# A change to a kernel

A Trainium2 kernel in raw Bass. Each change is traced through the code before it is run; then its result is given, and at the end why.

## The inputs

From the reference program:

~~~python
D_MODEL = 1024
BATCH = 1
SEQ = 256
DEPTH = 2
N_MIXERS = 4
F32 = jnp.float32
ROPE_THETA = 10000.0
DEEPNORM_ALPHA = (2.0 * DEPTH) ** 0.25
DEEPNORM_BETA = (8.0 * DEPTH) ** -0.25
LN_EPS = 1e-5
NEG_INF = -1e30
D_FF = ((8 * D_MODEL + 3 * 256 - 1) // (3 * 256)) * 256
RWKV_HEAD_DIM = 64
RWKV_HEADS = D_MODEL // RWKV_HEAD_DIM
RWKV_LORA_DECAY = 64
RWKV_LORA_ICLR = 64
RWKV_LORA_GATE = 128
RWKV_GN_EPS = 64e-5
GDN_HEAD_DIM = 128
GDN_HEADS = D_MODEL // GDN_HEAD_DIM
GDN_CONV = 4
GDN_CHUNK = 64
GDN_QKV = 3 * GDN_HEADS * GDN_HEAD_DIM
GDN_PROJ = 4 * GDN_HEADS * GDN_HEAD_DIM + 2 * GDN_HEADS
DIFF_HEADS = 8
DIFF_HEAD_DIM = D_MODEL // (2 * DIFF_HEADS)
ATTN_Q_BLOCK = 128
SWA_HEAD_DIM = 64
SWA_Q_HEADS = D_MODEL // SWA_HEAD_DIM
SWA_KV_HEADS = SWA_Q_HEADS // 8
SWA_WINDOW = 128
SWA_QKV = (SWA_Q_HEADS + 2 * SWA_KV_HEADS) * SWA_HEAD_DIM
N_META = 16
BLOCK = 128
SSD_HEADS = 8
SSD_HEAD_DIM = 64
SSD_D = SSD_HEADS * SSD_HEAD_DIM
SSD_GROUPS = 2
SSD_STATE = 64
def setup_inputs(seed=0):
    out = dict(first_inputs(seed))
    for name, value in second_inputs(seed + 1).items():
        if name != "x":
            out[name + "_2"] = value
    return out
def setup_inputs(seed=0):
    import zlib
    import numpy as np
    out = dict(_drawn_inputs(seed))
    spreads = {}
    factors = {'rwkv_w1': 8.0,
     'rwkv_w2': 8.0,
     'rwkv_a0': 5.752,
     'rwkv_k_k': 4.178,
     'rwkv_gn_g': 8.0,
     'rwkv_gn_b': 8.0,
     'gdn_norm_g': 8.0,
     'conv_b_2': 6.205,
     'd_skip_2': 8.0,
     'ssd_norm_g_2': 7.804,
     'fox_f_b_2': 27.984,
     'mla_q_norm_g_2': 8.0,
     'mla_kv_norm_g_2': 8.0}
    for name, (base, spread) in spreads.items():
        noise = np.random.default_rng([zlib.crc32(name.encode()), seed]).standard_normal(out[name].shape)
        drawn = base * np.exp(spread * noise) if base else spread * noise
        out[name] = jnp.asarray(drawn.astype(out[name].dtype))
    for name, factor in factors.items():
        out[name] = (out[name] * factor).astype(out[name].dtype)
    return out
~~~

## The kernel

This version passes the check below. Parts that the changes do not touch are left out, as marked.

~~~python
from contextlib import ExitStack
import numpy as np
import concourse.bass as bass
from concourse import mybir
ALU = mybir.AluOpType
ACT = mybir.ActivationFunctionType
F32 = mybir.dt.float32
F32R = mybir.dt.float32r
AX_X = mybir.AxisListType.X
P = 128
D = 1024
DT = D // P
SEQ = 256
# ... lines 14 to 26 left out
BANKS = 8
# ... lines 28 to 126 left out
def constants():
# ... lines 128 to 150 left out
    add("hsel8", np.concatenate([np.repeat(np.arange(8)[None, :] == j, P, 0) for j in range(8)], 1))
# ... lines 152 to 158 left out
    add("sel12", np.concatenate([np.repeat(np.arange(12)[:, None] == h, P, 1) for h in range(12)], 1))
# ... lines 160 to 178 left out
class Counts:
    def __init__(self):
        self.sent, self.taken, self.last = {}, {}, None
    def sig(self, sem):
        self.sent[sem] = self.sent.get(sem, 0) + 1
        self.last = (sem, self.sent[sem])
        return sem
    def nth(self, sem, n=1):
        self.taken[sem] = self.taken.get(sem, 0) + n
        return self.taken[sem]
def first_and_second_block(nc, stream, ada, params, consts, xin, cin, meta, out):
# ... lines 190 to 194 left out
    nv, na, ng = nc.vector, nc.scalar, nc.gpsimd
    with ExitStack() as ctx:
        def sb(name, shape):
            return ctx.enter_context(nc.sbuf_tensor(name, shape, F32))
# ... lines 199 to 216 left out
        par = sb("par", [P, PC["_n"]])
        con = sb("con", [P, CC["_n"]])
        cond = sb("cond", [P, DT])
        one = sb("one", [P, 1])
        acc = sb("acc", [P, 2, D])
        mods = sb("mods", [P, DEPTH, 48])
# ... lines 223 to 228 stand in the diff
        TOK = sb("TOK", [P, 2, 3, P])
        AZ = sb("AZ", [P, 2, 2, P])
        PP = sb("PP", [P, 4, P])
        cols = sb("cols", [P, 64])
        TC = sb("TC", [P, 3, 24])[:, :, :]
        prob_even = sb("prob_even", [P, 3, TALL])[:, :, :]
        masks = prob_even.rearrange("p a t -> p (a t)")[:, 0:CC["_all"] - CC["_n"]]
        WL = sb("WL", [P, DT, 4])[:, :, :]
        bank = [ctx.enter_context(nc.psum_tensor(f"bank{b}", [P, 512], F32)) for b in range(BANKS)]
# ... lines 238 to 249 left out
        vstep, astep, pool_step = sem("vector_step"), sem("scalar_step"), sem("pool_step")
        full = {r: [sem(f"bank{b}_full_for_{r}") for b in range(BANKS)] for r in ("vector", "scalar")}
        full_for_vector, full_for_scalar = full["vector"], full["scalar"]
        free = {r: [sem(f"bank{b}_free_by_{r}") for b in range(BANKS)] for r in ("vector", "scalar")}
# ... lines 254 to 264 left out
        v2p, a2p = sem("vector_result_for_tensor"), sem("scalar_result_for_tensor")
        v2a, a2v = sem("vector_result_for_scalar"), sem("scalar_result_for_vector")
# ... lines 267 to 291 left out
        def tl(i, j, T=SEQ, t0=0):
            return arena[:, i, j, t0:t0 + T]
        def pc(name, j=0, rows=P, width=1):
            return par[0:rows, PC[name] + j:PC[name] + j + width]
        def cm(name, w=P, off=0, rows=P, r0=0):
            return con[r0:rows, CC[name] + off:CC[name] + off + w]
        ident = cm("ident")
# ... lines 299 to 335 left out
        GRAM_BANKS = ((2, 3), (6, 7))
# ... lines 337 to 398 left out
        def _(eng):
            pe = Counts()
            prev = [None] * BANKS
            at, owed, given_back = [0], [], [0]
            def freed(b):
                r = prev[b] or "vector"
                n = pe.nth(free[r][b], 1 if prev[b] else 0)
                prev[b] = None
                return free[r][b], n
            def mm(o, l, r, start=True, stop_=True, hold=False):
                ins = nc.tensor.matmul(o, l, r, start=start, stop=stop_, skip_group_check=True)
                if owed and not hold:
                    ins.then_inc(owed.pop(0), 1)
                return ins
            def transpose_to(o, x, rows=P, hold=False):
                ins = nc.tensor.transpose(o, x, con[0:rows, CC["ident"]:CC["ident"] + rows])
# ... lines 415 to 417 left out
            def closing(b, reader):
                prev[b] = reader
                return full[reader][b]
            def told(b, reader):
                return full[reader][b]
# ... lines 423 to 527 left out
            def norm(T):
# ... lines 529 to 533 left out
                mm(bank[4][:, 0:T], cm("mean"), tl(XAS, 7, T, t0), False, True, hold=True).then_inc(told(4, "vector"), 1)
                eng.wait_ge(squared, pe.nth(squared, 8))
                mm(bank[5][:, 0:T], cm("mean"), tl(9, 7, T), False, True, hold=True).then_inc(told(5, "vector"), 1)
# ... lines 537 to 576 left out
            def row_sums(src_slot, b, reader, sel, width, wait=None):
                eng.wait_ge(*freed(b))
                for j in range(DT):
                    m = mm(bank[b][0:width, 0:SEQ], cm(sel, width, width * j), tl(src_slot, j), j == 0,
                           j == 7, hold=j == 7)
                    if j == 7:
                        m.then_inc(told(b, reader), 1)
            def spread(rows, sel, nrows, banks, close=closing):
                for j in range(DT):
                    b = banks[j // 2]
                    if j % 2 == 0:
                        eng.wait_ge(*freed(b))
                    m = mm(bank[b][:, 256 * (j % 2):256 * (j % 2) + SEQ], cm(sel, P, P * j, nrows), rows,
# ... lines 590 to 595 stand in the diff
                for f in range(DT):
                    m = mm(bank[b][:, f:f + 1], acc[:, n % 2, P * f:P * f + P], one[:, :], True, True, hold=f == 7)
                    if f == 7:
                        m.then_inc(piece_summed, 1)
                prev[b] = "vector"
            def stream_slab(a):
# ... lines 602 to 614 left out
            def sum_rows(n):
# ... lines 616 to 622 left out
                prev[6], prev[7] = None, "vector"
# ... lines 624 to 627 left out
            B4 = [0, 1, 2, 3]
            project("rwkv_k", 0, 8, 8, L[0], SEQ, B4, "scalar", ready=lerp_ready)
# ... lines 630 to 632 left out
            for k in range(8):
# ... lines 634 to 636 left out
                if k == 7:
                    m.then_inc(told(4, "scalar"), 1)
            owed.append(lerp_used)
            eng.wait_ge(lerp_ready, pe.nth(lerp_ready, 8))
            for k in range(8):
                wk = ring[:, ((at[0] - 8 + k) // BLOCKS) % RING, (at[0] - 8 + k) % BLOCKS, :]
                m = mm(bank[5][64:128, 0:SEQ], wk[:, 64:128], L[0](k), k == 0, k == 7, hold=k == 7)
                if k == 7:
                    m.then_inc(told(5, "scalar"), 1)
            owed.append(lerp_used)
            eng.wait_ge(a2p, pe.nth(a2p, 2))
            for n in range(8):
# ... lines 649 to 651 left out
                mm(bank[b][:, 0:SEQ], wk[0:64, :], small[0:64, 0, 0:SEQ], True, True, hold=True).then_inc(closing(b, "scalar"), 1)
                eng.wait_ge(*freed(b + 1))
                mm(bank[b + 1][:, 0:SEQ], wk[64:128, :], small[64:128, 0, 0:SEQ], True, True, hold=True).then_inc(closing(b + 1, "scalar"), 1)
            project("rwkv_r", 0, 8, 8, L[1], SEQ, B4, "scalar", ready=lerp_ready)
            owed.append(lerp_used)
            sum_piece(FIRST, 6, later_piece)
            project("rwkv_v", 0, 8, 8, L[0], SEQ, B4, "scalar", ready=lerp_ready)
# ... lines 659 to 661 left out
            project("g2", 0, 8, 1, lambda k: small[:, 1, 0:SEQ], SEQ, B4, "scalar", final=True)
# ... lines 663 to 665 left out
            row_sums(9, 4, "vector", "hsel", 16)
            eng.wait_ge(v2p, pe.nth(v2p))
            row_sums(3, 5, "scalar", "hsel", 16)
            eng.wait_ge(v2p, pe.nth(v2p))
# ... lines 670 to 688 left out
            def grams(g, j):
                banks = GRAM_BANKS[g]
# ... lines 691 to 828 left out
            prev[4] = None
            for c in (1, 2):
# ... lines 831 to 833 left out
                for j in range(DT):
                    for e in range(2):
# ... lines 836 to 839 left out
                        if last:
                            m.then_inc(closing(c, "vector"), 1)
# ... lines 842 to 844 left out
            for j in range(DT):
                b = B4[j % 4]
                eng.wait_ge(*freed(b))
                if j >= 4:
                    eng.wait_ge(v2p, pe.nth(v2p))
                for c in (1, 2, 3):
                    for e in range(2):
# ... lines 852 to 855 left out
                        if last:
                            m.then_inc(told(b, "vector"), 1)
            sum_rows(len(PIECES) - 2)
            eng.wait_ge(v2p, pe.nth(v2p, 4))
            row_sums(5, 4, "scalar", "hsel", 16)
# ... lines 861 to 863 left out
            spread(small[:, 0, 0:SEQ], "hselT", P, B4, told)
            eng.wait_ge(a2p, pe.nth(a2p))
            row_sums(3, 5, "vector", "hsel", 16)
# ... lines 867 to 869 left out
            eng.wait_ge(v2p, pe.nth(v2p))
            spread(small[:, 2, 0:SEQ], "hselT", P, B4)
            spread(small[:, 1, 0:SEQ], "hselT", P, B4)
            eng.wait_ge(v2p, pe.nth(v2p))
# ... lines 874 to 878 left out
            first_four("gdn", [("gdn_in", 0, n) for n in range(4)], SEQ, [told(b, "vector") for b in B4])
            prev[0:4] = ["scalar"] * 4
# ... lines 881 to 883 left out
            for k in range(8):
                c = slice(16 * k, 16 * k + 8)
                by_parts(bank[4][0:8, 0:SEQ], w_high[:, c], w_low[:, c], input_high("gdn", k, SEQ),
                         input_rest(k, SEQ), k == 0, k == 7, told(4, "scalar"))
            for k in range(8):
                c = slice(16 * k + 8, 16 * k + 16)
                by_parts(bank[5][0:8, 0:SEQ], w_high[:, c], w_low[:, c], input_high("gdn", k, SEQ),
                         input_rest(k, SEQ), k == 0, k == 7, told(5, "scalar"))
            project_by_parts("gdn", "gdn_in", 0, 20, SEQ, B4, "vector", n0=4, freed_by="scalar")
# ... lines 893 to 903 stand in the diff
                                 hold=n == 5)
                if n == 5:
                    m.then_inc(told(4, "vector"), 1)
            eng.wait_ge(v2p, pe.nth(v2p))
            gc, beta = arena[:, 9, 4, 0:SEQ], arena[:, 9, 0, 0:SEQ]
            def chunk_rows(row, cc):
# ... lines 910 to 912 left out
            def token_forms(p, hb):
                b = (4, 6, 7, 5)[hb]
                eng.wait_ge(*freed(b))
                for n, (s, c) in enumerate(((4, 0), (4, 1), (5, 0), (5, 1))):
                    m = transpose_to(bank[b][:, P * n:P * n + P], tl(s, 4 * p + hb)[:, P * c:P * c + P], hold=n == 3)
                    if n == 3:
                        m.then_inc(closing(b, "scalar"), 1)
            for p in range(2):
                for b in range(BANKS):
                    eng.wait_ge(*freed(b))
                mm(of_units(4), ident, mask64("later64").unsqueeze(1).to_broadcast([P, 8, 64]), True, False)
                for hb in range(4):
                    for cc in range(2):
                        last = hb == 3 and cc
                        m = mm(bank[4][half_rows(cc), P * hb:P * hb + P].rearrange("p (c f) -> p c f", c=2),
                               cm("sel12", 64, P * (4 * p + hb)), chunk_rows(gc, cc), False, True, hold=last)
                        if last:
                            m.then_inc(told(4, "scalar"), 1)
                for g in range(2):
                    for u in range(4):
                        h, tau = 4 * p + 2 * g + u // 2, u % 2
                        for cc in range(2):
# ... lines 935 to 938 left out
                            if last:
                                m.then_inc(told(2 + g, "vector"), 1)
                for hb in range(4):
                    for cc in range(2):
                        last = hb == 3 and cc
                        m = mm(bank[5][half_rows(cc), P * hb:P * hb + P].rearrange("p (c f) -> p c f", c=2),
                               cm("sel12", 64, P * (4 * p + hb)), chunk_rows(beta, cc), True, True, hold=last)
                        if last:
                            m.then_inc(closing(5, "vector"), 1)
                for hb in range(4):
                    b = 6 + hb // 2
                    m = mm(bank[b][:, SEQ * (hb % 2):SEQ * (hb % 2) + SEQ], cm("sel12", P, P * (4 * p + hb)), gc, True, True,
                           hold=hb % 2)
                    if hb % 2:
                        m.then_inc(told(b, "scalar"), 1)
# ... lines 954 to 969 left out
                for g in range(2):
                    b = 4 + g
                    for u in range(4):
                        for cc in range(2):
# ... lines 974 to 976 left out
                            if last:
                                m.then_inc(told(b, "vector"), 1)
                for g in range(2):
                    for u in range(4):
                        for cc in range(2):
# ... lines 982 to 984 left out
                            if last:
                                m.then_inc(told(6 + cc, "scalar"), 1)
                for c in range(4):
                    tau, cc = c // 2, c % 2
                    rows, ts = half_rows(cc), slice(64 * c, 64 * c + 64)
                    if c:
# ... lines 991 to 993 left out
                        for hb in range(4):
                            m = mm(bank[0][rows, P * hb:P * hb + P], DKEY[:, cc, hb, tau], DSTATE[:, hb], True, True,
                                   hold=hb == 3)
                            if hb == 3:
                                m.then_inc(told(0, "vector"), 1)
# ... lines 999 to 1005 left out
                    if c < 3:
                        for hb in range(4):
                            m = mm(bank[2][:, P * hb:P * hb + P], DTOK[rows, 2, hb, tau], DNEW[rows, hb, tau], True, True,
                                   hold=hb == 3)
                            if hb == 3:
                                m.then_inc(told(2, "vector"), 1)
                    for hb in range(4):
                        m = mm(bank[1][:, 64 * hb:64 * hb + 64], DNEW[rows, hb, tau],
                               GRAM[rows, hb // 2, hb % 2, tau, 0, 64:P], c == 0, True, hold=hb == 3)
# ... lines 1015 to 1024 stand in the diff
            norm(SEQ)
            T = TALL
            UA = lambda k: tl(US, k, T)
            QT = ((0, 128), (128, 128), (256, 16))
            def by_packed(o, lhs, rhs, hold):
                for i, (s0, sn) in enumerate(QT):
                    m = mm(o[:, s0:T], lhs(i, sn), rhs[0:sn, PK[i]:PK[i] + T - s0], i == 0, i == 2, hold=hold and i == 2)
                return m
            def mixer(l):
                first_four("mixer", [("mix_in", l, n) for n in range(4)], T, [told(b, "vector") for b in B4])
                prev[0:4] = ["scalar"] * 4
                eng.wait_ge(*freed(4))
                w_high, w_low = split_block(("dtf", l, 0, 0))
                for k in range(8):
                    c = slice(12 * k, 12 * k + 12)
                    by_parts(bank[4][0:12, 0:T], w_high[:, c], w_low[:, c], input_high("mixer", k, T),
                             input_rest(k, T), k == 0, k == 7, told(4, "scalar"))
                project_by_parts("mixer", "mix_in", l, 2, T, B4, "vector", n0=4, freed_by="scalar")
                project_by_parts("mixer", "mix_in", l, 13, T, B4, "scalar", n0=6)
# ... lines 1044 to 1047 left out
                for k in range(2):
                    m = mm(bank[4][:, 0:T], cm("ones"), tl(6, k, T), k == 0, k == 1, hold=k)
                    if k:
                        m.then_inc(told(4, "vector"), 1)
                mm(bank[5][:, 0:T], cm("ones"), tl(6, 2, T), True, True, hold=True).then_inc(told(5, "vector"), 1)
                project_by_parts("mixer", "kr", l, 1, T, [7], "vector", n0=1)
                left(-(-at[0] // BLOCKS))
                eng.wait_ge(v2p, pe.nth(v2p))
# ... lines 1056 to 1058 left out
                eng.wait_ge(v2p, pe.nth(v2p))
                eng.wait_ge(*freed(6))
                for i, (s0, sn) in enumerate(QT):
                    for n, row in enumerate((4, 5)):
# ... lines 1063 to 1065 left out
                        if i == 2 and n:
                            m.then_inc(told(6, "vector"), 1)
                eng.wait_ge(a2p, pe.nth(a2p))
                eng.wait_ge(v2p, pe.nth(v2p))
                for i, (s0, sn) in enumerate(QT):
                    b = (2, 3, 6)[i]
                    eng.wait_ge(*freed(b))
                    for j in range(4):
                        m = transpose_to(bank[b][0:sn, P * j:P * j + P], tl(2, j, T)[:, s0:s0 + sn], hold=j == 3)
                        if j == 3:
                            m.then_inc(closing(b, "vector"), 1)
                for i, (s0, sn) in enumerate(QT):
                    b = (7, 0, 1)[i]
                    eng.wait_ge(*freed(b))
                    for n, (s, j) in enumerate(((4, 2), (4, 3), (5, 2), (5, 3))):
                        m = transpose_to(bank[b][0:sn, P * n:P * n + P], tl(s, j, T)[:, s0:s0 + sn], hold=n == 3)
                        if n == 3:
                            m.then_inc(closing(b, "scalar"), 1)
                for g in range(2):
                    for i, (s0, sn) in enumerate(QT):
# ... lines 1086 to 1090 left out
                        if i != 1:
                            m.then_inc(closing(b, "vector"), 1)
# ... lines 1093 to 1196 left out
        def _(eng):
# ... lines 1198 to 1280 left out
            B4 = [0, 1, 2, 3]
# ... lines 1282 to 1315 left out
            act(slot(5)[:, :, 0:SEQ], slot(5)[:, :, 0:SEQ], ACT.Exp, scale=-DECAY_SCALE).then_inc(a.sig(a2v), 1)
            act(slot(9)[:, :, 0:SEQ], slot(9)[:, :, 0:SEQ], ACT.Exp, scale=DECAY_SCALE).then_inc(a.sig(a2v), 1)
            piece_rows(FIRST + PROJECTION_PIECES)
            for i in range(DT // 2):
                for g in range(2):
                    for tau in range(2):
                        b = 4 + tau
                        eng.wait_ge(full_for_scalar[b], a.nth(full_for_scalar[b]))
                        act(TOKENS[g][:, tau], bank[b][:, 0:384].rearrange("p (n f) -> p n f", n=3), ACT.Copy).then_inc(a.sig(astep), 1)
                        act(SIDES[g][:, tau, :, 0:64], bank[b][:, 384:512].rearrange("p (n f) -> p n f", n=2), ACT.Copy).then_inc(a.sig(free["scalar"][b]), 1)
# ... lines 1326 to 1339 left out
                for g in range(2):
                    for cc in (1, 0):
# ... lines 1342 to 1344 left out
                        act(halves(5), bank[b][:, 0:256].rearrange("p (c q f) -> p c q f", c=2, q=2)[:, :, 1], ACT.Copy).then_inc(a.sig(astep), 1)
                        if cc:
                            act(tl(2, j)[:, 64:P], bank[b][:, 256:320], ACT.Copy).then_inc(a.sig(free["scalar"][b]), 1)
                        else:
                            act(halves(2), bank[b][:, 256:512].rearrange("p (c h f) -> p c h f", c=2, h=2)[:, :, 0], ACT.Copy).then_inc(a.sig(a2v if j == DT - 1 else free["scalar"][b]), 1)
# ... lines 1350 to 1352 left out
            eng.wait_ge(v2a, a.nth(v2a, 4))
            act(slot(3)[:, :, 0:SEQ], slot(5)[:, :, 0:SEQ], ACT.Square).then_inc(a.sig(a2p), 1)
            eng.wait_ge(v2a, a.nth(v2a))
            act(small[0:16, 2, 0:SEQ], small[0:16, 2, 0:SEQ], ACT.Sqrt).then_inc(a.sig(a2v), 1)
# ... lines 1357 to 1363 left out
            eng.wait_ge(v2a, a.nth(v2a))
            def soft(r, T, alog):
                act(rows8(2, T, r), rows8(1, T, r), ACT.Abs).then_inc(a.sig(astep), 1)
                eng.wait_ge(*a.last)
                act(cols[0:r, 48:49], pc(alog, rows=r), ACT.Exp).then_inc(a.sig(astep), 1)
                act(rows8(2, T, r), rows8(2, T, r), ACT.Exp, scale=-1.0).then_inc(a.sig(a2v), 1)
            for n in range(24):
                b = n % 4
                if n == 3:
                    eng.wait_ge(full_for_scalar[4], a.nth(full_for_scalar[4]))
                    act(rows8(0), bank[4][0:8, 0:SEQ], ACT.Sigmoid).then_inc(a.sig(astep), 1)
                    eng.wait_ge(full_for_scalar[5], a.nth(full_for_scalar[5]))
                    act(rows8(1), bank[5][0:8, 0:SEQ], ACT.Identity, bias=pc("gdn_dtb", rows=8)).then_inc(a.sig(astep), 1)
                    eng.wait_ge(*a.last)
                    soft(8, SEQ, "gdn_alog")
                eng.wait_ge(v2a, a.nth(v2a))
                act(tl((2, 4, 5)[n // 8], n % 8), XX[:, b].rearrange("p a f -> p (a f)"), ACT.Silu).then_inc(a.sig(free["scalar"][b]), 1)
# ... lines 1381 to 1383 left out
            act(slot(8)[:, :, 0:SEQ], slot(2)[:, :, 0:SEQ], ACT.Square).then_inc(a.sig(astep), 1)
            act(slot(3)[:, :, 0:SEQ], slot(4)[:, :, 0:SEQ], ACT.Square).then_inc(a.sig(a2p), 1)
            for n in range(24, 32):
                b = n % 4
                eng.wait_ge(full_for_scalar[b], a.nth(full_for_scalar[b]))
                act(tl(6, n - 24), bank[b][:, 0:SEQ], ACT.Silu).then_inc(a.sig(free["scalar"][b]), 1)
# ... lines 1390 to 1397 stand in the diff
                    bias=rows8(4)[:, 64 * c + 63:64 * c + 64]).then_inc(a.sig(a2p if c == 3 else astep), 1)
            eng.wait_ge(ebeta_ready, 1)
            act(ebeta, cols[:, 16:32], ACT.Exp, scale=-1.0).then_inc(a.sig(a2v), 1)
            for p in range(2):
                eng.wait_ge(full_for_scalar[4], a.nth(full_for_scalar[4]))
                for u in range(8):
                    hb, tau = u // 2, u % 2
                    col = 16 + 8 * tau + 4 * p + hb
                    act(DECAY[:, hb // 2, u % 4], bank[4][:, 64 * u:64 * u + 64], ACT.Exp, bias=cols[:, col:col + 1]).then_inc(a.sig(decay_ready if u == 7 else astep), 1)
                for q in range(2):
                    eng.wait_ge(full_for_scalar[6 + q], a.nth(full_for_scalar[6 + q]))
                    act(GROW[:, 2 * q:2 * q + 2], bank[6 + q][:, :].rearrange("p (n f) -> p n f", n=2), ACT.Exp).then_inc(a.sig(grow_ready if q else astep), 1)
# ... lines 1410 to 1413 left out
                for hb in range(4):
                    b, h = (4, 6, 7, 5)[hb], 4 * p + hb
                    eng.wait_ge(full_for_scalar[b], a.nth(full_for_scalar[b]))
                    for tau in range(2):
                        by = lambda at: at[:, 8 * tau + h:8 * tau + h + 1]
                        act(DTOK[:, 1, hb, tau], bank[b][:, P * tau:P * tau + P], ACT.Copy, scale=by(ebeta)).then_inc(a.sig(astep), 1)
                        act(DTOK[:, 2, hb, tau], bank[b][:, P * tau:P * tau + P], ACT.Copy, scale=by(cols[:, 32:48])).then_inc(a.sig(astep), 1)
                    for tau in range(2):
                        act(DTOK[:, 0, hb, tau], bank[b][:, 256 + P * tau:256 + P * tau + P], ACT.Copy,
                            scale=cols[:, 8 * tau + h:8 * tau + h + 1]).then_inc(a.sig(free["scalar"][b] if tau else astep), 1)
                for cc in (0, 1):
                    eng.wait_ge(full_for_scalar[6 + cc], a.nth(full_for_scalar[6 + cc]))
                    act(DKEY[:, cc], bank[6 + cc][:, :].rearrange("p (h c f) -> p h c f", h=4, c=2), ACT.Copy).then_inc(a.sig(key_ready), 1)
                for c in range(4):
                    eng.wait_ge(full_for_scalar[1], a.nth(full_for_scalar[1]))
                    act(arena[:, 7, 4 * p:4 * p + 4, 64 * c:64 * c + 64], bank[1][:, 0:256].rearrange("p (h f) -> p h f", h=4), ACT.Copy).then_inc(a.sig(free["scalar"][1]), 1)
# ... lines 1430 to 1436 stand in the diff
            act(input_parts["ffn"][:, :, 0:META], arena[:, US, :, 0:META], ACT.Copy).then_inc(a.sig(a2g), 1)
            norm(SEQ, next_highs(3)), norm_out(3, SEQ)
            T = TALL
            QT = ((0, 128), (128, 128), (256, 16))
            def mixer(l):
                weights_high(STAGE_AT[4 + 3 * l] + 2)
                eng.wait_ge(v2a, a.nth(v2a))
                for n in range(6):
                    b = n % 4
                    if n == 3:
                        eng.wait_ge(full_for_scalar[4], a.nth(full_for_scalar[4]))
                        act(rows8(1, T, 12), bank[4][0:12, 0:T], ACT.Identity, bias=cols[0:12, 50:51], scale=cm("sign12", 1, 0, 12)).then_inc(a.sig(astep), 1)
                        eng.wait_ge(*a.last)
                        soft(12, T, f"alog{l}")
                    eng.wait_ge(v2a, a.nth(v2a))
                    act(tl(2, n, T), tl(3, 4 + b, T), ACT.Silu, bias=pc(f"conv_b{l}", n)).then_inc(a.sig(free["scalar"][b]), 1)
                    if n % 2 == 0:
                        weights_high(STAGE_AT[4 + 3 * l] + HIGHS + n // 2)
                for n in range(13):
# ... lines 1456 to 1458 left out
                    if n < 4:
                        act(tl(3, n, T), src, ACT.Silu).then_inc(a.sig(free["scalar"][b]), 1)
                    elif n < 6:
                        for e in range(2):
                            act(tl(7, 2 * (n - 4) + e, T), src, ACT.Copy, scale=cm("half_fox", 1, e)).then_inc(a.sig(free["scalar"][b] if e else astep), 1)
                    elif n < 10:
                        act(tl(4, n - 6, T), src, ACT.Copy).then_inc(a.sig(free["scalar"][b]), 1)
                    else:
                        act(tl(4, n - 6, T), src, ACT.Copy).then_inc(a.sig(free["scalar"][b]), 1)
# ... lines 1468 to 1471 left out
                eng.wait_ge(v2a, a.nth(v2a))
                act(small[:, 0:2, 0:T], small[:, 0:2, 0:T], ACT.Sqrt).then_inc(a.sig(a2v), 1)
                for n in range(2):
                    eng.wait_ge(full_for_scalar[n], a.nth(full_for_scalar[n]))
                    for e in range(2):
                        act(tl(7, 4 + 2 * n + e, T), bank[n][:, 0:T], ACT.Copy, scale=cm("half_mla", 1, e)).then_inc(a.sig(free["scalar"][n] if e else astep), 1)
                for n in range(4):
                    b = (0, 1, 4, 5)[n]
                    eng.wait_ge(full_for_scalar[b], a.nth(full_for_scalar[b]))
                    act(tl(5, n, T), bank[b][:, 0:T], ACT.Copy).then_inc(a.sig(free["scalar"][b] if n < 3 else a2p), 1)
                for i, (s0, sn) in enumerate(QT):
                    b = (7, 0, 1)[i]
                    eng.wait_ge(full_for_scalar[b], a.nth(full_for_scalar[b]))
                    act(FV[0:sn, i], bank[b][0:sn, 0:256], ACT.Copy).then_inc(a.sig(astep), 1)
                    act(MV[0:sn, i], bank[b][0:sn, 256:512], ACT.Copy).then_inc(a.sig(free["scalar"][b]), 1)
# ... lines 1487 to 1489 left out
                def exps(h):
                    for i, (q0, qn) in enumerate(QT):
                        x = prob(h)[0:qn, i, 0:q0 + qn]
                        eng.wait_ge(logits_masked, a.nth(logits_masked))
                        act(x, x, ACT.Exp, scale=-1.0, bias=least(h, i, qn), accum_out=total(h, i, qn)).then_inc(a.sig(a2v), 1)
# ... lines 1495 to 1498 left out
                def attended(p):
                    b = 6 + p % 2
                    eng.wait_ge(full_for_scalar[b], a.nth(full_for_scalar[b]))
                    act(tl(US, 4 + p, T), bank[b][:, 0:T], ACT.Copy).then_inc(a.sig(free["scalar"][b]), 1)
# ... lines 1503 to 1541 left out
        def _(eng):
# ... lines 1543 to 1732 left out
            S = lambda i: slot(i)[:, :, 0:SEQ]
# ... lines 1734 to 1749 left out
            def two(s, q, T=SEQ):
                return arena[:, s, 2 * q:2 * q + 2, 0:T]
            def pair(b, w_=512):
                return bank[b][:, 0:w_].rearrange("p (n f) -> p n f", n=2)
# ... lines 1754 to 1846 left out
            nv.tensor_scalar(small[0:16, 2, 0:SEQ], bank[5][0:16, 0:SEQ], 1.0 / 64, 64e-5, ALU.mult, ALU.add).then_inc(v.sig(v2a), 1)
            eng.wait_ge(a2v, v.nth(a2v))
            nv.reciprocal(small[0:16, 2, 0:SEQ], small[0:16, 2, 0:SEQ]).then_inc(v.sig(v2p), 1)
            modulation(len(PIECES) - 1, 7)
            for q in range(4):
                eng.wait_ge(full_for_vector[q], v.nth(full_for_vector[q]))
                nv.tensor_tensor(two(5, q), two(5, q), pair(q), ALU.mult).then_inc(v.sig(free["vector"][q]), 1)
            eng.wait_ge(*v.last)
            for j in range(DT):
                nv.tensor_scalar(tl(5, j), tl(5, j), pc("gn_g", j), pc("gn_b", j), ALU.mult, ALU.add).then_inc(v.sig(vstep), 1)
            for q in range(4):
                eng.wait_ge(full_for_vector[q], v.nth(full_for_vector[q]))
                nv.tensor_tensor(two(3, q), two(8, q), pair(q), ALU.mult).then_inc(v.sig(free["vector"][q]), 1)
            eng.wait_ge(*v.last)
            nv.tensor_tensor(S(5), S(5), S(3), ALU.add).then_inc(v.sig(vstep), 1)
            eng.wait_ge(*v.last)
            nv.tensor_tensor(S(5), S(5), arena[:, US, :, META:TALL], ALU.mult).then_inc(v.sig(v2p), 1)
# ... lines 1864 to 1875 left out
            norm(1, SEQ, v2a)
            def softplus(r, T):
                R = lambda n: arena[0:r, 9, n, 0:T]
                eng.wait_ge(a2v, v.nth(a2v))
                nv.tensor_scalar(R(3), R(2), 2.0, None, ALU.add).then_inc(v.sig(vstep), 1)
                eng.wait_ge(*v.last)
                nv.reciprocal(R(3), R(3)).then_inc(v.sig(vstep), 1)
# ... lines 1883 to 1896 left out
            def convolve(n, b, dst, T, weights, stride):
                eng.wait_ge(full_for_vector[b], v.nth(full_for_vector[b]))
                tap = lambda t: pc(weights, stride * t + n)
                nv.tensor_scalar(dst, bank[b][:, 0:T], tap(3), None, ALU.mult).then_inc(v.sig(vstep), 1)
                for s in (1, 2, 3):
                    eng.wait_ge(*v.last)
                    nv.scalar_tensor_tensor(out=dst[:, s:T], in0=bank[b][:, 0:T - s], scalar=tap(3 - s),
                                                 in1=dst[:, s:T], op0=ALU.mult, op1=ALU.add).then_inc(v.sig(v2a if s == 3 else vstep), 1)
# ... lines 1905 to 1913 left out
            eng.wait_ge(*v.last)
            nv.memset(arena[:, 9, 0], 0.0).then_inc(v.sig(vstep), 1)
            nv.memset(arena[:, 9, 4], 0.0).then_inc(v.sig(vstep), 1)
            nv.memset(small[:, 1:3], 0.0).then_inc(v.sig(vstep), 1)
            eng.wait_ge(*v.last)
            for n in range(24):
# ... lines 1920 to 1934 stand in the diff
                    nv.tensor_tensor(two(s, q), two(s, q), pair(q), ALU.mult).then_inc(v.sig(free["vector"][q]), 1)
            eng.wait_ge(full_for_vector[4], v.nth(full_for_vector[4]))
            nv.tensor_copy(cols[:, 0:16], bank[4][:, 0:16]).then_inc(v.sig(vstep), 1)
            nv.tensor_scalar(cols[:, 16:32], bank[4][:, 16:32], -1.0, None, ALU.mult).then_inc(v.sig(ebeta_ready), 1)
            nv.tensor_copy(cols[:, 32:48], bank[4][:, 32:48]).then_inc(v.sig(v2p), 1)
            eng.wait_ge(a2v, v.nth(a2v))
            nv.tensor_tensor(ebeta, ebeta, cols[:, 0:16], ALU.mult).then_inc(v.sig(ebeta_ready), 1)
            for p in range(2):
                eng.wait_ge(decay_ready, v.nth(decay_ready))
                for g in range(2):
# ... lines 1945 to 1953 left out
                    nv.scalar_tensor_tensor(out=mine[:, :, 0:64], in0=LRAW[:, g], scalar=-1.0,
                                            in1=bank[5][:, 256 * g:256 * g + 256].rearrange("p (u f) -> p u f", u=4),
                                            op0=ALU.mult, op1=ALU.mult).then_inc(v.sig(free["vector"][5] if g else vstep), 1)
# ... lines 1957 to 1974 left out
                for c in range(4):
# ... lines 1976 to 1982 left out
                    eng.wait_ge(full_for_vector[2], v.nth(full_for_vector[2]))
                    if c == 0:
                        nv.tensor_copy(DSTATE, bank[2][:, :].rearrange("p (h f) -> p h f", h=4)).then_inc(v.sig(delta_state), 1)
                        continue
                    for hb in range(4):
                        nv.scalar_tensor_tensor(out=DSTATE[:, hb], in0=DSTATE[:, hb], scalar=GROW[:, hb, 64 * c + 63:64 * c + 64],
# ... lines 1989 to 2002 stand in the diff
            residual(SEQ, lambda j: mod1[:, 1, 40 + j:41 + j])
            norm(3, SEQ)
            T = TALL
            QT = ((0, 128), (128, 128), (256, 16))
            def mixer(l):
                eng.wait_ge(*v.last)
                nv.memset(arena[:, 9, 5:7, :], 0.0).then_inc(v.sig(vstep), 1)
                eng.wait_ge(*v.last)
                nv.tensor_tensor(cols[0:12, 50:51], pc(f"dtb{l}", rows=12), cm("sign12", 1, 0, 12), ALU.mult).then_inc(v.sig(v2a), 1)
                R = lambda n: arena[0:12, 9, n, 0:T]
                for n in range(6):
                    convolve(n, n % 4, tl(3, 4 + n % 4, T), T, f"conv_w{l}", 6)
                    if n == 5:
# ... lines 2016 to 2019 left out
                        nv.tensor_tensor_scan(R(5), cm("ones", 1, 0, 12).to_broadcast([12, T]), R(6), 0.0,
# ... lines 2021 to 2024 left out
                nv.tensor_tensor(tl(4, 7, T), bank[6][:, 0:T], cm("cos", T), ALU.mult).then_inc(v.sig(free["vector"][6]), 1)
# ... lines 2026 to 2029 left out
                nv.tensor_scalar(small[:, 1, 0:T], bank[5][:, 0:T], 1.0 / 128, EPS_LN, ALU.mult, ALU.add).then_inc(v.sig(v2a), 1)
                eng.wait_ge(a2v, v.nth(a2v))
                nv.reciprocal(small[:, 0:2, 0:T], small[:, 0:2, 0:T]).then_inc(v.sig(vstep), 1)
                eng.wait_ge(*v.last)
                for k in range(3):
                    nv.scalar_tensor_tensor(out=tl(4, 4 + k, T), in0=tl(4, 4 + k, T),
                                                 scalar=pc(f"mlaq{l}", k) if k < 2 else pc(f"mlakv{l}"),
                                                 in1=small[:, k // 2, 0:T], op0=ALU.mult, op1=ALU.mult).then_inc(v.sig(v2p if k == 2 else vstep), 1)
                eng.wait_ge(full_for_vector[7], v.nth(full_for_vector[7]))
                nv.tensor_tensor(tl(8, 6, T), bank[7][:, 0:T], cm("sin", T), ALU.mult).then_inc(v.sig(free["vector"][7]), 1)
                eng.wait_ge(*v.last)
                eng.wait_ge(*cosines)
                nv.tensor_tensor(tl(4, 7, T), tl(4, 7, T), tl(8, 6, T), ALU.add).then_inc(v.sig(v2p), 1)
                eng.wait_ge(*v.last)
                eng.wait_ge(full_for_vector[2], v.nth(full_for_vector[2]))
                nv.tensor_tensor(tl(8, 6, T), bank[2][:, 0:T], cm("cos", T), ALU.mult).then_inc(v.sig(free["vector"][2]), 1)
                eng.wait_ge(full_for_vector[3], v.nth(full_for_vector[3]))
                nv.tensor_tensor(tl(8, 7, T), bank[3][:, 0:T], cm("sin", T), ALU.mult).then_inc(v.sig(free["vector"][3]), 1)
# ... lines 2048 to 2055 left out
                for i, (s0, sn) in enumerate(QT):
                    nv.tensor_copy(TC[0:sn, i, 0:12], bank[6][0:sn, 24 * i:24 * i + 12]).then_inc(v.sig(vstep), 1)
                    nv.tensor_scalar(TC[0:sn, i, 12:24], bank[6][0:sn, 24 * i + 12:24 * i + 24], -1.0, None, ALU.mult).then_inc(v.sig(v2p if i == 2 else vstep), 1)
                eng.wait_ge(*v.last)
                for i, (s0, sn) in enumerate(QT):
                    b = (2, 3, 6)[i]
                    eng.wait_ge(full_for_vector[b], v.nth(full_for_vector[b]))
                    nv.tensor_tensor(XD[0:sn, i].rearrange("p (h f) -> p h f", h=8),
                                          bank[b][0:sn, :].rearrange("p (h f) -> p h f", h=8),
                                          TC[0:sn, i, 0:8].unsqueeze(2).to_broadcast([sn, 8, 64]), ALU.mult).then_inc(v.sig(free["vector"][b]), 1)
                for g in range(2):
                    for i, (s0, sn) in enumerate(QT):
# ... lines 2068 to 2070 left out
                        nv.tensor_tensor(CB[0:sn, g, PK[i]:PK[i] + T - s0], bank[b][0:sn, o:o + T - s0],
                                         cm("until_packed", T - s0, PK[i], sn), ALU.mult).then_inc(v.sig(free["vector"][b] if i != 1 else vstep), 1)
# ... lines 2073 to 2312 left out
~~~

## The check

Each version is built for the chip and then run in the instruction-level simulator with its race detector on. The run must end, and the outputs must be finite and agree with the reference within bounds. A version can fail by a data race, a semaphore race, a deadlock, NaN or inf, wrong values, a read of memory that it has not written, or a refusal by the build. The simulator fills memory that was never written with NaN and refuses most reads of bytes that still belong to an earlier tile. The race detector takes semaphore waits and drains, with what follows from them, as order. Queue order serves between TensorE's matmuls and transposes, except in the row-tile case below; on another engine it does not order a compute instruction's write after an earlier compute instruction's read, whatever the distance. It also counts as data races, when nothing orders them, two engines on one PSUM bank and 32-partition quadrant, reads included; two matmuls from different row tiles of one tiling mode into one bank and quadrant; and two Pool instructions in which different Q7 cores both read or both write the same 16 partitions, the cores being counted from each operand's start partition. A wait on an engine's compute instruction covers its earlier compute instructions. Most reads of SBUF or PSUM bytes last written under another tensor's name are refused, padding included.

## Change 1, to the kernel above

~~~diff
--- before.py
+++ after.py
@@ -223,6 +223,7 @@
         mod1 = sb("mod1", [P, DEPTH, 48])
         lnc = sb("lnc", [P, 10, 4, DT])
         small = sb("small", [P, 3, TALL])
+        head_scale = sb("head_scale", [P, 2, DT, 2])
         silu_t = sb("silu_t", [P, 2, TALL])
         XX = sb("XX", [P, 4, 2, P])
         ZZ = sb("ZZ", [P, 4, P])
@@ -590,6 +591,24 @@
                            True, True, hold=j % 2)
                     if j % 2:
                         m.then_inc(close(b, "vector"), 1)
+            def token_sums(src_slot, b):
+                eng.wait_ge(*freed(b))
+                for h in range(DT):
+                    for c in range(2):
+                        m = mm(bank[b][:, 2 * h + c:2 * h + c + 1], tl(src_slot, h)[:, P * c:P * c + P], one[:, :],
+                               True, True, hold=h == 7 and c)
+                m.then_inc(told(b, "vector"), 1)
+            def spread_scale(i, banks):
+                for h in range(DT):
+                    b = banks[h // 2]
+                    if h % 2 == 0:
+                        eng.wait_ge(*freed(b))
+                    for c in range(2):
+                        o = SEQ * (h % 2) + P * c
+                        m = mm(bank[b][:, o:o + P], head_scale[:, i, h, c:c + 1].to_broadcast([P, P]), ident,
+                               True, True, hold=h % 2 and c)
+                    if h % 2:
+                        m.then_inc(closing(b, "vector"), 1)
             def sum_piece(n, b, ready):
                 eng.wait_ge(ready, pe.nth(ready))
                 eng.wait_ge(*freed(b))
@@ -893,11 +912,12 @@
             project_by_parts("gdn", "gdn_in", 0, 8, SEQ, B4, "scalar", n0=24)
             left(-(-at[0] // BLOCKS))
             eng.wait_ge(a2p, pe.nth(a2p))
-            row_sums(8, 4, "vector", "hsel8", 8)
-            row_sums(3, 5, "vector", "hsel8", 8)
+            token_sums(8, 4)
+            token_sums(3, 5)
             eng.wait_ge(v2p, pe.nth(v2p))
-            spread(small[:, 2, 0:SEQ], "sel12", P, B4)
-            spread(small[:, 1, 0:SEQ], "sel12", P, B4)
+            spread_scale(0, B4)
+            eng.wait_ge(v2p, pe.nth(v2p))
+            spread_scale(1, B4)
             eng.wait_ge(a2p, pe.nth(a2p))
             for n, (row, c) in enumerate(((0, 0), (0, 1), (4, 0), (4, 1), (5, 0), (5, 1))):
                 m = transpose_to(bank[4][:, 8 * n:8 * n + 8], arena[0:8, 9, row, P * c:P * c + P], rows=8,
@@ -1015,10 +1035,11 @@
                         if hb == 3:
                             m.then_inc(closing(1, "scalar"), 1)
             eng.wait_ge(a2p, pe.nth(a2p))
-            row_sums(8, 5, "vector", "hsel8", 8)
+            token_sums(8, 5)
             eng.wait_ge(v2p, pe.nth(v2p))
-            spread(small[:, 2, 0:SEQ], "sel12", P, B4)
-            eng.wait_ge(v2p, pe.nth(v2p))
+            spread_scale(0, B4)
+            prev[0:4] = [None] * 4
+            eng.wait_ge(v2p, pe.nth(v2p, 4))
             out_projection("gdn_out", 0, 8, lambda k: tl(7, k), SEQ)
             norm(SEQ)
             ffn("ffn_in", "ffn_in", "ffn_out", 1, SEQ, FT)
@@ -1390,8 +1411,9 @@
                 if n % 2 == 0 and HIGHS + n // 2 < STAGE_SLABS["gdn"]:
                     weights_high(STAGE_AT[1] + HIGHS + n // 2)
             eng.wait_ge(v2a, a.nth(v2a))
-            act(small[0:8, 2, 0:SEQ], small[0:8, 2, 0:SEQ], ACT.Sqrt).then_inc(a.sig(astep), 1)
-            act(small[0:8, 1, 0:SEQ], small[0:8, 1, 0:SEQ], ACT.Sqrt).then_inc(a.sig(a2v), 1)
+            act(head_scale[:, 0], head_scale[:, 0], ACT.Sqrt).then_inc(a.sig(a2v), 1)
+            eng.wait_ge(v2a, a.nth(v2a))
+            act(head_scale[:, 1], head_scale[:, 1], ACT.Sqrt).then_inc(a.sig(a2v), 1)
             for c in range(4):
                 t = slice(64 * c, 64 * c + 64)
                 act(rows8(5)[:, t], rows8(4)[:, t], ACT.Exp, scale=-1.0,
@@ -1430,7 +1452,7 @@
             eng.wait_ge(*a.last)
             act(slot(8)[:, :, 0:SEQ], slot(7)[:, :, 0:SEQ], ACT.Square).then_inc(a.sig(a2p), 1)
             eng.wait_ge(v2a, a.nth(v2a))
-            act(small[0:8, 2, 0:SEQ], small[0:8, 2, 0:SEQ], ACT.Sqrt).then_inc(a.sig(a2v), 1)
+            act(head_scale[:, 0], head_scale[:, 0], ACT.Sqrt).then_inc(a.sig(a2v), 1)
             first_highs(2)
             norm(SEQ), norm_out(2, SEQ)
             ffn(2, SEQ)
@@ -1920,15 +1942,16 @@
                 convolve(n, n % 4, XX[:, n % 4].rearrange("p a f -> p (a f)"), SEQ, "gdn_conv", 24)
                 if n == 5:
                     decay_rows()
-            eng.wait_ge(full_for_vector[4], v.nth(full_for_vector[4]))
-            nv.tensor_scalar(small[0:8, 2, 0:SEQ], bank[4][0:8, 0:SEQ], 1.0, 1e-6, ALU.mult, ALU.add).then_inc(v.sig(vstep), 1)
-            eng.wait_ge(full_for_vector[5], v.nth(full_for_vector[5]))
-            nv.tensor_scalar(small[0:8, 1, 0:SEQ], bank[5][0:8, 0:SEQ], 1.0, 1e-6, ALU.mult, ALU.add).then_inc(v.sig(v2a), 1)
+            for i in range(2):
+                eng.wait_ge(full_for_vector[4 + i], v.nth(full_for_vector[4 + i]))
+                nv.tensor_scalar(head_scale[:, i], bank[4 + i][:, 0:16].rearrange("p (h c) -> p h c", c=2), 1.0, 1e-6,
+                                 ALU.mult, ALU.add).then_inc(v.sig(v2a), 1)
             eng.wait_ge(a2v, v.nth(a2v))
-            nv.reciprocal(small[0:8, 2, 0:SEQ], small[0:8, 2, 0:SEQ]).then_inc(v.sig(vstep), 1)
+            nv.reciprocal(head_scale[:, 0], head_scale[:, 0]).then_inc(v.sig(vstep), 1)
             eng.wait_ge(*v.last)
-            nv.tensor_scalar(small[0:8, 2, 0:SEQ], small[0:8, 2, 0:SEQ], P ** -0.5, None, ALU.mult).then_inc(v.sig(vstep), 1)
-            nv.reciprocal(small[0:8, 1, 0:SEQ], small[0:8, 1, 0:SEQ]).then_inc(v.sig(v2p), 1)
+            nv.tensor_scalar(head_scale[:, 0], head_scale[:, 0], P ** -0.5, None, ALU.mult).then_inc(v.sig(v2p), 1)
+            eng.wait_ge(a2v, v.nth(a2v))
+            nv.reciprocal(head_scale[:, 1], head_scale[:, 1]).then_inc(v.sig(v2p), 1)
             for s in (2, 4):
                 for q in range(4):
                     eng.wait_ge(full_for_vector[q], v.nth(full_for_vector[q]))
@@ -1989,14 +2012,18 @@
                                                 in1=bank[2][:, P * hb:P * hb + P], op0=ALU.mult,
                                                 op1=ALU.add).then_inc(v.sig(delta_state if hb == 3 else vstep), 1)
             eng.wait_ge(full_for_vector[5], v.nth(full_for_vector[5]))
-            nv.tensor_scalar(small[0:8, 2, 0:SEQ], bank[5][0:8, 0:SEQ], 1.0 / P, 1e-6, ALU.mult, ALU.add).then_inc(v.sig(v2a), 1)
-            eng.wait_ge(a2v, v.nth(a2v))
-            nv.reciprocal(small[0:8, 2, 0:SEQ], small[0:8, 2, 0:SEQ]).then_inc(v.sig(v2p), 1)
+            nv.tensor_scalar(head_scale[:, 0], bank[5][:, 0:16].rearrange("p (h c) -> p h c", c=2), 1.0 / P, 1e-6,
+                             ALU.mult, ALU.add).then_inc(v.sig(v2a), 1)
+            for q in range(4):
+                nv.scalar_tensor_tensor(out=two(7, q), in0=two(7, q), scalar=pc("gdn_norm"), in1=two(6, q),
+                                        op0=ALU.mult, op1=ALU.mult).then_inc(v.sig(vstep), 1)
+                if q == 0:
+                    eng.wait_ge(a2v, v.nth(a2v))
+                    nv.reciprocal(head_scale[:, 0], head_scale[:, 0]).then_inc(v.sig(v2p), 1)
             for q in range(4):
                 eng.wait_ge(full_for_vector[q], v.nth(full_for_vector[q]))
-                nv.tensor_tensor(two(7, q), two(7, q), pair(q), ALU.mult).then_inc(v.sig(free["vector"][q]), 1)
-            eng.wait_ge(*v.last)
-            nv.scalar_tensor_tensor(out=S(7), in0=S(7), scalar=pc("gdn_norm"), in1=S(6), op0=ALU.mult, op1=ALU.mult).then_inc(v.sig(v2p), 1)
+                eng.wait_ge(vstep, v.sent[vstep])
+                nv.tensor_tensor(two(7, q), two(7, q), pair(q), ALU.mult).then_inc(v.sig(v2p), 1)
             residual(SEQ, lambda j: mod1[:, 1, 16 + j:17 + j])
             norm(2, SEQ)
             ffn(2, SEQ)
~~~

### Trace

1. Hunks in order.
 - A new SBUF tensor `head_scale` [P, 2, DT, 2], 32 fp32 values or 128 bytes per partition.
 - New helpers `token_sums` (bank `b`, `one`, `told`) and `spread_scale` (banks 0-3, `head_scale`, `ident`, `closing`).
 - PE, q/k site: two token sums into banks 4 and 5, then v2p, spread 0, v2p, spread 1.
 - PE, output site: token sums into bank 5, v2p, spread 0, `prev[0:4] = [None] * 4`, v2p by 4.
 - Scalar, q/k site: two Sqrts, each raising a2v, with one more v2a wait. Scalar, output site: one Sqrt on `head_scale[:, 0]`.
 - Vector, q/k site: two v2a, two a2v waits, two v2p.
 - Vector, output site: the gate multiply moves ahead of the scale multiply, and four v2p replace four bank frees and one v2p.

2. `token_sums` arithmetic. The stationary operand is `tl(src_slot, h)[:, P * c:P * c + P]`, 128 dims by 128 tokens; the moving operand is `one[:, :]`, [128, 1]. The output is [128, 1], the sum over dims for each token. h=0 c=0 goes to column 0, h=3 c=1 to column 7, h=7 c=1 to column 15. GDN has 8 heads of 128, so tile h is head h. Does each start=True destroy earlier columns? The Trainium skill's PSUM page says that `first_mm` clears bits, not data. No column accumulates twice, so all 16 survive. `one` already serves as the summing operand in `sum_piece`.

3. `spread_scale` arithmetic. out[m, n] = sum over k of head_scale[k, i, h, c] * ident[k, n] = head_scale[n, i, h, c]. Partition m is a dim and column n a token, the layout that `pair(q)` multiplies. h=0 gives columns 0-255 of bank 0, h=1 columns 256-511, h=7 the upper half of bank 3. Is the broadcast stationary legal? It has partitions in dim 0 and a free step of 0. The skill's SBUF page takes partitions from dim 0 and any element step after it, and this one stays within the row. Output is 128 columns at a time, inside one bank.

4. Holds. In `token_sums` only h=7 c=1 is held, and that `m` gets `told`. In `spread_scale` the instruction with h odd and c=1 is held and gets `closing`. h=7 c=0 gives `h == 7 and c` = 0, so it may carry an owed increment without a second one. No instruction carries both.

5. q/k counts. v2a: `for i in range(2)` sends two; scalar waits once before Sqrt 0 and once before Sqrt 1. a2v: two sent; Vector waits before reciprocal 0 and before reciprocal 1; the later `ebeta` a2v still meets the third wait. v2p: one from the `P ** -0.5` scaling, one from reciprocal 1; PE takes one before each spread. The next v2p, from cols 32:48, meets the PE wait after the transposes. All agree.

6. Could the two spreads block each other? `spread_scale(1, B4)` needs `free["vector"][0]` for bank 0, raised by Vector's s=2, q=0 multiply. Vector reaches it after reciprocal 1, which needs only Sqrt 1. Sqrt 1 needs the second v2a, sent before either spread. There is no cycle.

7. Hazards on `head_scale` at this site. Sqrt 0 follows the tensor_scalar through v2a; reciprocal 0 follows through a2v; the scaling follows through `eng.wait_ge(*v.last)`. Sqrt 1 touches index 1 while Vector works on index 0, so the bytes are disjoint. Roles: slot 8 holds squares of slot 2 (q) in index 0 with P ** -0.5, and slot 3 the squares of slot 4 (k) in index 1. The loop `for s in (2, 4)` consumes them in that order.

8. Banks 4 and 5 are now written on all four quadrants, where only partitions 0-7 were written before. Is any reader of the other quadrants still running? PE waited a2p from the second Square, which follows the 24 scalar Silus, and these follow Vector's convolutions; earlier readers of those banks on both engines lie behind that chain. Later, the transposes into bank 4 come after a v2p, and Vector's reads of both banks precede that increment, so they are covered.

9. Output site, reuse of `head_scale[:, 0]`. The old PE reads ended before Vector passed the first `full_for_vector[q]` waits, so the overwrite is ordered. Bank 5 is read as [P, 8, 2], 16 columns, all written.

10. Early gate multiply. `two(7, q)` is written in place while Square reads slot 7. Is Square finished? Square raises a2p, PE waits for it before `token_sums(8, 5)`, and Vector waits on `full_for_vector[5]`. That also covers scalar's writes of slots 6 and 7. The squares were taken before the gate, and the products commute, so values hold.

11. Vector's order: gate q=0 (vstep), a2v wait, reciprocal (v2p), gates q=1, 2, 3 (vstep). Then `eng.wait_ge(vstep, v.sent[vstep])` holds the count of gate q=3, and it stays constant because the multiplies raise v2p. Every read of `two(7, q)` is thus ordered after its gate. The reciprocal waits only for Sqrt, which waits only for v2a, so nothing circles back.

12. Frees. Vector no longer raises `free["vector"][0..3]` here. Does PE still expect them? `spread_scale` left `prev` as "vector", but `prev[0:4] = [None] * 4` makes `freed` use `pe.nth(..., 0)`, a count already taken. Real protection comes from `pe.nth(v2p, 4)`: all four multiplies have read banks 0-3 and written slot 7. v2p sent is 1+4, taken is 1+4. The body of `out_projection` is left out, but it sees a consistent `prev`.

13. Dropped uses of `small`. Rows 1 and 2 are still cleared, with no reader in the changed section; the mixer writes `small[:, 0:2, 0:T]` before its Sqrt. Growth of 128 bytes is small and the total cannot be formed. Operands are legal: each Vector instruction has at most one PSUM input, and all start at partition 0.

14. Weighing. No count disagrees and no access was left unordered. The riskiest new access is the in-place gate on slot 7 followed by the scale multiply, closed by `eng.wait_ge(full_for_vector[5], ...)` and `eng.wait_ge(vstep, v.sent[vstep])`. The bank reuse after the `None` reset is closed by `pe.nth(v2p, 4)`. What remains is the unseen `out_projection` and the builder's view of a step-0 stationary operand. A pass is forecast.

Verdict before the run: it passes the check (chance of passing: 88 in 100).

### Result

The version passed the check. It also gave the right result on a Trainium2 chip.

## Why change 1 passed

A near version deadlocked:

~~~text
DeadlockException: Deadlock detected!
simulate(): machine quiescent with 14 timeline(s) still parked — deadlock:
  Core 0: PE is stuck at I-6727 (EventSemaphore, just before kernel.py:410): bank1_free_by_vector (Sem146) is 7 and must be >= 8. Everything found on this core that adds to it has run; DVE I-20590 (TensorTensor, kernel.py:1957) is the last in program order.
  Core 0: DVE is stuck at I-20809 (TensorTensor, kernel.py:1572): bank3_full_for_vector (Sem132) is 53 and must be >= 54. PE I-6728 (Matmult, kernel.py:
~~~

From that version to this one:

~~~diff
--- before.py
+++ after.py
@@ -1039,4 +1039,5 @@
             eng.wait_ge(v2p, pe.nth(v2p))
             spread_scale(0, B4)
+            prev[0:4] = [None] * 4
             eng.wait_ge(v2p, pe.nth(v2p, 4))
             out_projection("gdn_out", 0, 8, lambda k: tl(7, k), SEQ)
~~~

`spread_scale` ends each of banks 0 to 3 with `closing(b, "vector")`, which sets `prev[b]` to "vector". The next `freed(b)` would therefore ask for one more increment of `free["vector"][b]`. In the output section this change makes Vector's last multiplies raise `v2p` instead of `free["vector"][q]`, so that increment is never sent for this use.

`prev[0:4] = [None] * 4` cancels the claim: `freed` then calls `pe.nth(..., 0)` and asks only for the count already taken. The order comes from `eng.wait_ge(v2p, pe.nth(v2p, 4))`. Its four increments come from multiplies that have read the banks and written slot 7, and `out_projection` reads slot 7.

The near version lacks only the reset line. Its message has PE waiting for `bank1_free_by_vector` at 8 while it stands at 7, and every increment found has run. That is the one missing free. DVE waits for `bank3_full_for_vector` at 54 with 53 reached, likely a later result that the parked PE never produces. Why bank 1 shows first lies in left-out code that `out_projection` runs. The rule comes from the code's `freed` and the message.

The trace in hindsight. The forecast was right. Step 12 decided it: it set the removed frees against `prev[0:4] = [None] * 4` and `pe.nth(v2p, 4)`, and its count of 1+4 sent and 1+4 taken recounts correctly. Step 12 rests partly on the unseen `out_projection`. In step 13 the mixer's write of row 0 of `small` is left out; only the write of row 1 is printed. Step 14 left open that body and the step-0 stationary operand; the build, the simulator pass and the correct chip result settle both for this version. Steps 10 and 11 closed the in-place gate through `full_for_vector[5]` and the `vstep` wait.

To carry over. When a reader's per-bank free increments are replaced by a shared semaphore, check that the writer's bookkeeping for those banks is reset after the last `closing` and before the next `freed`, and that the shared wait counts every reader.
